# A change to a kernel

A Trainium2 kernel in raw Bass for eight cores. Each change is traced through the code before it is run; then its result is given, and at the end why.

## The inputs

From the reference program:

~~~python
D_MODEL = 1024
BATCH = 1
SEQ = 512
DEPTH = 1
N_META = 16
N_HEADS = 16
N_KV_HEADS = 4
HEAD_DIM = 64
Q_GROUP = N_HEADS // N_KV_HEADS
WINDOW = 128
BLOCK = 128
SSM_WIDTH = D_MODEL // 2
SSM_GROUP_CH = 16
SSM_GROUPS = SSM_WIDTH // SSM_GROUP_CH
SSM_STATE = 64
N_DIR = 2
DT_MIN = 1e-3
DT_MAX = 1e-1
D_FF = 2816
EPS = 1e-6
NEG = -1e30
ATTN_Q = N_HEADS * HEAD_DIM
ATTN_KV = N_KV_HEADS * HEAD_DIM
SPLITS = [ATTN_Q, ATTN_Q + ATTN_KV, ATTN_Q + 2 * ATTN_KV,
          ATTN_Q + 2 * ATTN_KV + SSM_WIDTH,
          ATTN_Q + 2 * ATTN_KV + SSM_WIDTH + D_MODEL]
IN_COLS = ATTN_Q + 2 * ATTN_KV + SSM_WIDTH + 2 * D_MODEL
kernel_name = "hybrid_s5_swa_macaron_encoder"
~~~

The reference program's inputs, by name, type and shape, before any split over the cores:

~~~text
x: float32 [1, 512, 1024]
meta_tokens: float32 [16, 1024]
ffn1_norm: float32 [1, 1024]
ffn1_w_gate: float32 [1, 1024, 2816]
ffn1_w_up: float32 [1, 1024, 2816]
ffn1_w_down: float32 [1, 2816, 1024]
mix_norm: float32 [1, 1024]
w_in: float32 [1, 1024, 4096]
ssm_lam_re: float32 [1, 2, 32, 64]
ssm_lam_im: float32 [1, 2, 32, 64]
ssm_log_dt: float32 [1, 2, 32]
ssm_b_re: float32 [1, 2, 32, 64, 16]
ssm_b_im: float32 [1, 2, 32, 64, 16]
ssm_c_re: float32 [1, 2, 32, 16, 64]
ssm_c_im: float32 [1, 2, 32, 16, 64]
ssm_d: float32 [1, 512]
ssm_w_glu: float32 [1, 512, 512]
attn_sink: float32 [1, 16]
w_branch_ssm: float32 [1, 512, 1024]
w_branch_attn: float32 [1, 1024, 1024]
w_out: float32 [1, 1024, 1024]
ffn2_norm: float32 [1, 1024]
ffn2_w_gate: float32 [1, 1024, 2816]
ffn2_w_up: float32 [1, 1024, 2816]
ffn2_w_down: float32 [1, 2816, 1024]
final_norm: float32 [1024]
~~~

## The kernel

This version passes the check below. Parts that the changes do not touch are left out, as marked.

~~~python
import math
from contextlib import ExitStack
import numpy as np
import concourse.bass as bass
from concourse import mybir
F32 = mybir.dt.float32
F32R = mybir.dt.float32r
ALU = mybir.AluOpType
ACT = mybir.ActivationFunctionType
AX = mybir.AxisListType
CORES = 8
P = 128
D = 1024
KD = D // P
SEQ, META = 512, 16
T = META + SEQ
# ... lines 17 to 19 left out
REST = T - FULL * P
FF = 2816
KF = FF // P
FH = KF // 2
HALF = T // 2
EPS = 1e-6
HALVES = [slice(0, KD // 2), slice(KD // 2, KD)]
HEADS, KVH, DH, QG = 16, 4, 64, 4
WINDOW = 128
AHEAD = OWN + WINDOW
BLOCKS = (T - WINDOW - AHEAD) // OWN + 1
# ... lines 31 to 33 left out
GROUPS, STATE, CH = 32, 64, 16
SSM = GROUPS * CH
KS = SSM // P
GB = P // CH
CHUNK = 8
NCH = T // CHUNK
OCH = OWN // CHUNK
PCH = 72
COL_Q, COL_K, COL_V = 0, HEADS * DH, (HEADS + KVH) * DH
COL_U = (HEADS + 2 * KVH) * DH
COL_GS = COL_U + SSM
COL_GA = COL_GS + D
GELU_CUBIC = 0.044715
GELU_SCALE = GELU_CUBIC * 2.0 * math.sqrt(2.0 / math.pi)
# ... lines 48 to 58 stand in the diff
def c_down(half, m):
    return half * (FH + KD) + FH + m
C_U = 2 * (FH + KD)
C_K = C_U + 2
C_V = C_K + 1
C_Q = C_V + 1
C_GATE = C_Q + 4
C_GLU = C_GATE + 8
C_BA = C_GLU + 1
# ... lines 68 to 76 left out
ACC_BANK = [2, 3, 3, 3, 3, 3, 3, 1, 2, 3, 0, 1, 2] + [j % 2 for j in range(UP2)] + [2, 3]
TR_BANK = [4, 4, 3, 3, 3, 3, 5, 6, 7, 6, 7, 4, 5] + [4 + j % 2 for j in range(UP2)] + [6, 7]
BLOCK_END = ([C_Q + 2 * n + 1 for n in range(6)] + [C_GLU, C_BA + 1, C_BA + 3, C_BS, C_BS + 1, C_OUT + 2, C_OUT + 3]
             + [C_UP2 + 2 * j + 1 for j in range(UP2)] + [C_END - 1] * 2)
# ... lines 81 to 86 stand in the diff
S_HI = S_ADDED + ADDED
S_X = S_HI + 2
S_MORE = S_X + 1
S_SCAN = S_MORE + 2
# ... lines 91 to 97 stand in the diff
    free = {n: OPENED.get(n, n - SLOTS) for n in range(N_SLOTS)}
    for c in range(C_END):
        n = min(range(SLOTS if c < C_Q else N_SLOTS), key=lambda n: free[n])
        assert free[n] < c
        slot.append(n)
        before.append(last.get(n, OPENED[n] if n in (S_HI, S_HI + 1, S_X) else None))
# ... lines 104 to 106 left out
DIST_AFTER = BEFORE.index(C_V)
# ... lines 108 to 112 left out
class Chain:
    def __init__(self, eng, sem):
        self.eng, self.sem, self.n = eng, sem, 0
    def __call__(self, ins):
        self.n += 1
        ins.then_inc(self.sem, 1)
        self.eng.wait_ge(self.sem, self.n)
def after(eng, sem, n):
    if n > 0:
        eng.wait_ge(sem, n)
def build(nc, tokens, key_distance, ssm_mask, ffn1_norm, ffn1_w_gate, ffn1_w_up, ffn1_w_down, mix_norm, w_in,
# ... lines 124 to 126 left out
    with ExitStack() as ctx:
        def sb(name, shape, dt=F32, stack=ctx):
            return stack.enter_context(nc.sbuf_tensor(name, shape, dt))
# ... lines 130 to 147 left out
        dist_area = over_x(T)
# ... lines 149 to 153 left out
        u_own = over_x(GROUPS, OCH)
        row_pick = over_x(4, OCH)
        group_pick = over_x(4)
        with ExitStack() as s0:
            ring = sb("ring", [P, SLOTS, CW], stack=s0)
        ring_lo = sb("ring_lo", [P, SLOTS, CW], F32R)
        with ExitStack() as s0:
            wh = sb("wh", [P, 2, CW], F32R, s0)
        wh_slot = sb("wh_slot", [P, 2, CW])
        ident = sb("ident", [P, P])
# ... lines 164 to 166 left out
        dskip = sb("dskip", [P, KS])
        own_group = sb("own_group", [P, GB, CH])
        rstd_b = sb("rstd_b", [P, T])
        rcol = sb("rcol", [P, FULL + 3])
        var = sb("var", [P, FULL + 1])
        expo = sb("expo", [P, 1])
        first_copy = sb("first_copy", [P, 1])
# ... lines 174 to 179 stand in the diff
        ssum, sq = sums[:, 0:T], sums[:, T:2 * T]
        phase = sums[:].rearrange("p (q g k) -> p q g k", q=2, g=GB)
        diag = sb("diag", [P, FULL + 1, P])
        rk = diag[0:1, 0, :]
        raw_row = diag[:].rearrange("p t n -> p (t n)")
        c_raw = raw_row[:, 0:2 * P].rearrange("p (q n) -> p q n", q=2)
# ... lines 186 to 220 stand in the diff
            sin_ = sb("sin_", [P, 2, 2, GB, NCH], stack=s2)
            tu = sb("tu", [P, 2, 2, GB, OCH], stack=s2)
            sx = sb("sx", [P, 2, 2, GB, OCH], stack=s2)
            kT = sb("kT", [P, 2, T], stack=s2)
            vt = sb("vt", [P, KTILES, KVH * DH], stack=s2)
            mx = sb("mx", [P, TILES], stack=s2)
            negm = sb("negm", [P, TILES], stack=s2)
            sk = sb("sk", [P, TILES], stack=s2)
# ... lines 229 to 238 stand in the diff
            sig = sb("sig", [P, KS, OWN], stack=s2)
            ysf = sb("ysf", [P, KS, OWN], stack=s2)
            mg = sb("mg", [P, 2, 2, KD // 2, OWN], stack=s2)
            sqo = sb("sqo", [P, KD, OWN], stack=s2)
            yas = sb("yas", [P, KD, OWN], stack=s2)
            f1 = sb("f1", [P, 2, 4 * OWN], stack=s2)
            ssq_o = sb("ssq_o", [P, OWN], stack=s2)
# ... lines 246 to 256 stand in the diff
        toep_dram = nc.dram_tensor("toep_kept", [KS, CHUNK, CH, GB, P], F32, kind="Internal").ap()
        u_dram = nc.dram_tensor("u_regroup", [KS, GB, CH, CHUNK, NCH], F32, kind="Internal").ap()
        x_loaded = [sem("x_loaded0"), sem("x_loaded1")]
# ... lines 260 to 264 left out
        w_hi, w_lo, chunk_done = sem("w_hi"), sem("w_lo"), sem("chunk_done")
# ... lines 266 to 271 left out
        (ssm_in, ct_mm, ct_ev, bb_ready, w1t_ready, w1t_mm, w1_ev, phase_ready, kernels_ready, lag_mm, lag_ev,
         krow_mm, krow_ev, lag0_ready, w1_kept, cp_kept, phase_kept, toep_kept) = (sem(n) for n in (
            "ssm_in", "ct_mm", "ct_ev", "bb_ready", "w1t_ready", "w1t_mm", "w1_ev", "phase_ready", "kernels_ready",
            "lag_mm", "lag_ev", "krow_mm", "krow_ev", "lag0_ready", "w1_kept", "cp_kept", "phase_kept", "toep_kept"))
# ... lines 276 to 278 left out
        w1_in, cp_in, toep_in, phase_in = ([sem(f"{n}{par}") for par in (0, 1)] for n in (
            "w1_in", "cp_in", "toep_in", "phase_in"))
        decay_ready = sem("decay_ready")
        (sin_mm, sin_ev, sx_ready, u_own_ready, y_mm, y_rows, y_turned, y_ev, gelu_arg, gelu_exp, z_ready, picks_made
# ... lines 283 to 290 left out
        own = [{k: sem(f"own_{k}_{n}") for k in ("sq_ready", "ssq_mm", "var_ready", "rstd_ready", "xn_ready")}
# ... lines 292 to 295 left out
        F, B = slice(0, STATE), slice(STATE, P)
        def tile(t):
            return slice(t * P, min((t + 1) * P, T))
# ... lines 299 to 314 left out
        def key_pieces(row):
            blocks = row[..., AHEAD:AHEAD + BLOCKS * OWN].rearrange("p (b n) -> p b n", n=OWN)[:, :, 0:META]
            return row[..., 0:AHEAD], blocks, row[..., T - WINDOW:T]
        def of_keys(row):
            blocks = row[..., AHEAD:KEYS - WINDOW].rearrange("p (b n) -> p b n", n=META)
            return row[..., 0:AHEAD], blocks, row[..., KEYS - WINDOW:KEYS]
# ... lines 321 to 340 stand in the diff
            return ring_lo[:, SLOT[c]]
        def value_at(t):
            return (4 + t // 2, t % 2 * KVH * DH)
# ... lines 344 to 348 left out
        def _(sp):
            def weight_chunk(c, parts, first_half=None):
                if BEFORE[c] is not None:
                    sp.wait_ge(chunk_done, BEFORE[c] + 1)
                elif S_ADDED <= SLOT[c] < S_HI:
                    all_kept(sp)
                elif S_MORE <= SLOT[c] < S_SCAN:
                    sp.wait_ge(sin_mm, 2 * KS)
                elif S_SCAN <= SLOT[c] < S_KEYS:
                    sp.wait_ge(y_mm, KS)
                elif SLOT[c] == S_KEYS:
                    sp.wait_ge(pv_mm, TILES)
                if first_half is not None:
                    sp.dma_start(*first_half).then_inc(half_loaded, 16)
                for dst, src in parts:
                    sp.dma_start(dst, src).then_inc(w_loaded[SLOT[c]], LOAD // len(parts))
                if c == DIST_AFTER:
                    for b in (0, 1):
                        for dst, src in zip(of_keys(dist[b * OWN:(b + 1) * OWN, :]), key_pieces(key_distance)):
                            sp.dma_start(dst, src).then_inc(dist_in, 16)
            def cols_of(c, first, n, w, k0, nk, col):
                return (raw(c)[:, first:first + nk * n].rearrange("p (k n) -> p k n", k=nk),
                        kview(w)[:, k0:k0 + nk, col:col + n])
            for half in (0, 1):
                cols = slice(half * D // 2, (half + 1) * D // 2)
                sp.dma_start(x_nat[0:REST, FULL, cols], tokens[FULL * P:T, cols]).then_inc(x_loaded[half], 16)
                sp.dma_start(x_nat[:, 0:FULL, cols], tokens[0:FULL * P, cols].rearrange("(t p) n -> p t n", p=P)
                             ).then_inc(x_loaded[half], 16)
            for half in (0, 1):
                for f in range(half * FH, (half + 1) * FH):
                    c = c_up(f)
                    parts = [cols_of(c, 0, P, ffn1_w_gate[0], 0, KD, f * P),
                             cols_of(c, KD * P, P, ffn1_w_up[0], 0, KD, f * P)]
                    if c == 0:
                        weight_chunk(c, parts[1:], parts[0])
                    else:
                        weight_chunk(c, parts)
                for m in range(KD):
                    c = c_down(half, m)
# ... lines 388 to 402 stand in the diff
                    c = C_BA + 2 * n + a
                    weight_chunk(c, [cols_of(c, 0, 512, w_branch_attn[0], 4 * a, 4, n * 512)])
            for n in (0, 1):
                c = C_BS + n
                weight_chunk(c, [cols_of(c, 0, 512, w_branch_ssm[0], 0, KS, n * 512)])
            for k in (0, 1):
                for n in (0, 1):
                    c = C_OUT + 2 * k + n
                    weight_chunk(c, [cols_of(c, 0, 512, w_out[0], 4 * k, 4, n * 512)])
            for j in range(UP2 - 1):
                for k in (0, 1):
                    c = C_UP2 + 2 * j + k
                    weight_chunk(c, [cols_of(c, 0, 512, (ffn2_w_gate[0], ffn2_w_up[0])[j % 2], 4 * k, 4, j // 2 * 512)])
            for k in (0, 1):
                c = C_UP2 + 2 * (UP2 - 1) + k
                rows = raw(c).rearrange("p (k q n) -> p k q n", k=4, q=2)
                weight_chunk(c, [(rows[:, :, q, :], kview(w)[:, 4 * k:4 * k + 4, WIDE * 512:FF])
                                 for q, w in enumerate((ffn2_w_gate[0], ffn2_w_up[0]))])
            for j in range(KF // 2):
                c = C_DOWN2 + j
                if c < C_END - 1:
                    weight_chunk(c, [cols_of(c, 0, D, ffn2_w_down[0], 2 * j, 2, 0)])
                else:
                    weight_chunk(c, [cols_of(c, D, D, ffn2_w_down[0], 2 * j + 1, 1, 0)],
                                 cols_of(c, 0, D, ffn2_w_down[0], 2 * j, 1, 0))
            for h, part in enumerate(HALVES):
                sp.wait_ge(own[1]["xn_ready"], h + 1)
# ... lines 430 to 432 left out
        def _(pool):
# ... lines 434 to 460 left out
            step(pool.memset(ident[:], 0.0))
            step(pool.affine_select(out=ident[:], in_=ident[:], compare_op=ALU.not_equal, fill=1.0, base=0,
# ... lines 463 to 471 left out
            step(pool.affine_select(out=own_group[:], in_=own_group[:], compare_op=ALU.is_ge, fill=0.0, base=0,
                                    pattern=[[-CH, GB], [0, CH]], channel_multiplier=1))
            step(pool.affine_select(out=own_group[:], in_=own_group[:], compare_op=ALU.is_ge, fill=0.0, base=CH - 1,
                                    pattern=[[CH, GB], [0, CH]], channel_multiplier=-1))
# ... lines 476 to 480 left out
            pool.tensor_copy(lam_raw[:, 2], dt_raw.unsqueeze(2).to_broadcast([GROUPS, 2, STATE])
# ... lines 482 to 484 left out
                pool.tensor_tensor(rcol[:, 0:FULL + 1], var[:], expo[:].to_broadcast([P, FULL + 1]), ALU.pow
                                   ).then_inc(norms[n]["rcol_ready"], 1)
            def state_params(i):
# ... lines 488 to 499 stand in the diff
                pool.wait_ge(norms[0]["sum_ready"], k + 1)
                pool.tensor_tensor(ssum, ssum, t1[:, k % 2], ALU.add).then_inc(norms[0]["sum_ready"], 1)
            token_rstd(0)
# ... lines 503 to 521 left out
            ts(tn(M0), tn(A_), 0.35, ALU.is_le)
            ts(tn(M1), tn(A_), -0.35, ALU.is_ge)
            tt(tn(M0), tn(M0), tn(M1), ALU.mult)
            ts(tn(M1), tn(M0), -1.0, ALU.mult, 1.0, ALU.add)
# ... lines 526 to 534 left out
            tt(tn(LBR), tn(ER), tn(COS), ALU.mult)
            tt(tn(LBI), tn(ER), tn(SINR), ALU.mult)
            tt(tn(X_), tn(E1), tn(COS), ALU.mult)
            tt(tn(X_), tn(X_), tn(COSM1), ALU.add)
            tt(tn(DEN), tn(LR), tn(LR), ALU.mult)
            tt(tn(M0), tn(LI), tn(LI), ALU.mult)
            tt(tn(DEN), tn(DEN), tn(M0), ALU.add)
            tt(tn(CR), tn(X_), tn(LR), ALU.mult)
            tt(tn(M0), tn(LBI), tn(LI), ALU.mult)
            tt(tn(CR), tn(CR), tn(M0), ALU.add)
            tt(tn(CI), tn(LBI), tn(LR), ALU.mult)
            tt(tn(M0), tn(X_), tn(LI), ALU.mult)
            tt(tn(CI), tn(CI), tn(M0), ALU.subtract)
            tt(tn(R8), tn(ER), tn(ER), ALU.mult)
            tt(tn(R8), tn(R8), tn(R8), ALU.mult)
            tt(tn(R8), tn(R8), tn(R8), ALU.mult)
            powers(PW, tn(LBR), tn(LBI))
            u1, u2, tmp2 = [tn(COS), tn(SINR)], [tn(X_), tn(U2I)], [tn(M0), tn(M1)]
# ... lines 553 to 556 left out
            powers(UA, tn(UB + 8), tn(UB + 17))
            pool.sem_inc(powers_ready, 1)
            for i in range(KS):
                if i + 1 < KS:
                    pool.wait_ge(ct_mm, i + 1)
# ... lines 562 to 577 stand in the diff
                after(pool, sx_ready, i - 1)
                step(pool.tensor_copy(decay[:, par],
                                      prm[:, R8, i * GB:(i + 1) * GB].unsqueeze(2).to_broadcast([P, GB, NCH])))
# ... lines 581 to 611 stand in the diff
            spread_decay(3)
            output_kernels_in(2)
            output_kernels_in(3)
            for s in own:
# ... lines 616 to 618 left out
        def _(pe):
            def chunk_ready(c):
                if c < C_Q:
# ... lines 622 to 625 left out
            def half_of(k):
                return slice(k % 2 * OWN, (k % 2 + 1) * OWN)
            def stand(bank, c, t0, nk, x_hi, x_lo, ready=None, from_k=0, beside=None):
                for k in range(nk):
                    if ready is not None:
                        pe.wait_ge(ready, from_k + k + 1)
                    cols = slice((t0 + k) * P, (t0 + k + 1) * P)
                    for n, (w, xt) in enumerate(((hi(c), x_hi), (hi(c), x_lo), (left(c), x_hi))):
                        for a in (0, 1):
                            ins = pe.matmul(PS[:, bank + a, 0:HALF], w[:, cols],
# ... lines 636 to 654 left out
            def sum_squares(n):
                s = norms[n]
                pe.wait_ge(s["sum_ready"], KD + 1)
                for t in range(FULL + 1):
                    cols = tile(t)
# ... lines 660 to 669 left out
            def ssm_evacuated(c):
                for i, stage in ssm_slots(c):
                    if stage == 0:
                        pe.wait_ge(ct_ev, i + 1)
                    if stage == 4:
                        pe.wait_ge(w1_ev, 2 * i + 2)
# ... lines 676 to 699 left out
            def ssm_lags(c, h):
                banks = ssm_banks(c)
                for i, stage in ssm_slots(c):
                    if stage != 6:
                        continue
                    if h == 0:
                        pe.wait_ge(kernels_ready, i + 1)
# ... lines 707 to 716 left out
            def up_chunk(f):
# ... lines 718 to 758 left out
                stand(4 * b + 2, c, KD, KD, xh, xl, beside=beside).then_inc(chunk_done, 1)
            def down_chunk(half, m):
# ... lines 761 to 775 left out
                stand(down_bank(half, m), c, 0, FH, gh, gl, gl_ready if m == 0 else None, half * FH, beside
                      ).then_inc(chunk_done, 1)
# ... lines 778 to 797 left out
            for j in (0, 1):
                c = C_U + j
                chunk_ready(c)
                for t in (0, 1):
# ... lines 802 to 805 left out
                    stand(2 * bt, c, t * KD, KD, xh, xl, norms[1]["xl_ready"] if bt == 0 else None
                          ).then_inc(chunk_done if t else u_mm, 1)
# ... lines 808 to 813 left out
            for a in (0, 1):
                pe.wait_ge(u_ready, a + 1)
                stand(2 * a, C_K, a * KD, KD, xh, xl).then_inc(chunk_done if a else k_mm, 1)
            nv = KVH * DH
            def value_tile(t):
                bank, o = value_at(t)
                back = slice(T - WINDOW, T)
                of_hi, of_lo = ((xh[:, :, 0:P], xl[:, :, 0:P]), xk, (xh[:, :, back], xl[:, :, back]))[t]
                for k in range(KD):
                    for n, (xt, w) in enumerate(((of_hi, hi(C_V)), (of_hi, left(C_V)), (of_lo, hi(C_V)))):
# ... lines 824 to 830 left out
            def own_chunk(n, k):
                c = C_Q + 2 * n + k
                chunk_ready(c)
                if k == 0:
                    if n == 1:
                        pe.wait_ge(v_ready, 1)
                    if n == 2:
                        pe.wait_ge(ev_ready, B_Q + 2)
                    after(pe, gates_ev, n - 2)
# ... lines 840 to 857 stand in the diff
                    four = slice(4 * h, 4 * h + 4)
                    q = 2 * par + h
# ... lines 860 to 866 stand in the diff
            def turn_y(n):
                pe.wait_ge(y_rows, n + 1)
                for t in range(CHUNK):
                    for h in (0, 1):
                        o = PS[h * OWN:(h + 1) * OWN, 5, n * P:(n + 1) * P].rearrange("p (r t k) -> p r t k", r=2, t=CHUNK)
                        ins = pe.matmul(o[:, :, t, :], y_row[:, n, t * 4 * CH:(t + 1) * 4 * CH], row_pick[:, h::2, :],
                                        start=True, stop=True)
                ins.then_inc(y_turned, 1)
            def scores(t):
                a, b, rp = t // 4, t // 2 % 2, t % 2
                part = slice(b * DH, (b + 1) * DH)
                if t == 0:
                    pe.wait_ge(sin_ev, 6 * KS)
                after(pe, biased, t - 3)
# ... lines 881 to 884 left out
            def turn_probs(t):
                pe.wait_ge(p_ready, t + 1)
                after(pe, pt_act, t)
                for j in range(KTILES):
                    ins = pe.transpose(PS[:, 2, tile(j)], sc[:, t % 3, tile(j)], ident[:])
                ins.then_inc(t_mm, 1)
            def values(t):
# ... lines 892 to 894 left out
                for j in range(KTILES):
                    for r in (0, 1):
                        own = slice(r * OWN, (r + 1) * OWN)
# ... lines 898 to 900 left out
            pe.wait_ge(u_ready, KS)
# ... lines 902 to 910 left out
            ins.then_inc(chunk_done, 1)
# ... lines 912 to 940 left out
            for t in range(TILES):
# ... lines 942 to 951 left out
                if t == TILES - 2:
# ... lines 953 to 955 left out
                    stream(ACC_BANK[B_GLU], C_GLU, lambda j: z[:, j * OWN:(j + 1) * OWN], KS, True, True
                           ).then_inc(chunk_done, 1)
# ... lines 958 to 962 left out
            for n in (0, 1):
                b = B_BA + n
                for a in (0, 1):
                    c = C_BA + 2 * n + a
                    chunk_ready(c)
                    stream(ACC_BANK[b], c, lambda j: yas[:, a * QG + j, :], QG, a == 0, a == 1).then_inc(chunk_done, 1)
# ... lines 969 to 971 left out
            for n in (0, 1):
                b = B_BS + n
                chunk_ready(C_BS + n)
                stream(ACC_BANK[b], C_BS + n, lambda j: ysf[:, j, :], KS, True, True).then_inc(chunk_done, 1)
# ... lines 976 to 978 left out
            for k in (0, 1):
                pe.wait_ge(mg_ready, k + 1)
                for n in (0, 1):
                    c = C_OUT + 2 * k + n
                    chunk_ready(c)
                    stream(ACC_BANK[B_OUT + n], c, lambda j: mg[:, k, 0, j, :], 4, k == 0, k == 1,
                           B_OUT if k == 1 and n == 1 else None).then_inc(chunk_done, 1)
# ... lines 986 to 988 left out
            def up_sum_squares():
                pe.wait_ge(own[0]["sq_ready"], 1)
                for a in (0, 1):
                    ins = pe.matmul(PS[a * OWN:(a + 1) * OWN, 5, 0:1], ssq_o[:], ones[:, 0:1], start=True, stop=True)
                ins.then_inc(own[0]["ssq_mm"], 1)
# ... lines 994 to 999 left out
            for j in range(UP2):
                b = B_UP2 + j
                for k in (0, 1):
# ... lines 1003 to 1006 left out
                    if j == 0:
                        pe.wait_ge(own[0]["xn_ready"], k + 1)
                    stream(ACC_BANK[b], c, lambda i: xn[:, 4 * k + i, :], 4, k == 0, k == 1).then_inc(chunk_done, 1)
# ... lines 1010 to 1017 left out
            for j in range(KF // 2 - 1):
# ... lines 1019 to 1023 left out
                ins.then_inc(chunk_done, 1)
# ... lines 1025 to 1033 left out
            down_part(last, 1, 1).then_inc(chunk_done, 1)
            for n in (0, 1):
                turn(B_DOWN2 + n)
            for h, part in enumerate(HALVES):
                pe.wait_ge(own[1]["sq_ready"], h + 1)
                for k in range(part.start, part.stop):
                    ins = pe.matmul(PS[0:OWN, 5, 0:1], sqo[:, k, :], ones[:, 0:1], start=k == 0, stop=k == KD - 1)
            ins.then_inc(own[1]["ssq_mm"], 1)
            pe.wait_ge(own[1]["rstd_ready"], 1)
# ... lines 1043 to 1045 left out
        def _(act):
# ... lines 1047 to 1052 left out
            def evacuate(b):
                if b == B_DOWN2:
                    act.wait_ge(down2_half, 1)
                else:
                    act.wait_ge(chunk_done, BLOCK_END[b] + 1)
                after(act, tr_mm, b - 1)
# ... lines 1059 to 1071 left out
            def rstd_out(n):
                act.wait_ge(norms[n]["bcast_mm"], 1)
                act.activation(rstd_b[:, 0:FULL * P], PS[:, 6, :], ACT.Copy)
                act.activation(rstd_b[:, FULL * P:T], PS[:, 7, 0:REST], ACT.Copy).then_inc(norms[n]["rstd_ready"], 1)
            def ssm_kernels(c, stages):
                banks = ssm_banks(c)
                for i, stage in ssm_slots(c):
                    if stage not in stages:
                        continue
                    if stage == 0:
                        act.wait_ge(ct_mm, i + 1)
                        after(act, lag_mm, i)
                        act.activation(cT[:].rearrange("p a n -> p (a n)"), PS[:, banks[1], 0:2 * P], ACT.Copy
# ... lines 1085 to 1103 stand in the diff
            def late_constants():
                with nc.allow_non_contiguous_dma("gains and parameters, a few KB"):
                    for n, g in enumerate((mix_norm[0], ffn2_norm[0], final_norm)):
                        act.dma_start(gains[:, n + 1, :], g.rearrange("(k p) -> p k", p=P)).then_inc(const_loaded, 16)
                    act.wait_ge(consts_made, 1)
                    act.dma_start(dskip[:], ssm_d[0].rearrange("(b p) -> p b", p=P)).then_inc(const_loaded, 16)
# ... lines 1110 to 1114 left out
            def up_step(f):
# ... lines 1116 to 1118 left out
                if f == 0:
                    act.wait_ge(lam_tr, 1)
                    act.activation(prm[:, LR:LI + 1].rearrange("p q g -> p (q g)"), PS[:, 5, 0:2 * GROUPS], ACT.Copy)
                    act.activation(tn(DT), PS[:, 5, 2 * GROUPS:3 * GROUPS], ACT.Exp).then_inc(act_small_done, 1)
# ... lines 1123 to 1130 left out
                if f == FH:
                    act.wait_ge(chunk_done, c_down(0, KD - 1) + 1)
# ... lines 1133 to 1148 left out
            for k in range(KD):
# ... lines 1150 to 1155 left out
                if k == 6:
                    act.wait_ge(w_loaded[SLOT[0]], LOAD)
                    act.activation(hi(0)[:, KD * P:CW], raw(0)[:, KD * P:CW], ACT.Copy).then_inc(w_hi, 1)
            for k in (KD - 2, KD - 1):
                norm_square(0, k)
            for half in (0, 1):
                for f in range(half * FH, (half + 1) * FH):
                    up_step(f)
                    if f == 1:
# ... lines 1165 to 1168 left out
                        act.activation(tn(SINR), tn(R_), ACT.Sin).then_inc(act_small_done, 1)
# ... lines 1170 to 1175 left out
            def regroup_in(later):
                gs = slice(GB, GROUPS) if later else slice(0, GB)
                act.wait_ge(u_out[later], 16 * (KS - 1) if later else 16)
                for s in range(CHUNK):
                    act.dma_start(U[s * CH:(s + 1) * CH, gs, :],
                                  u_dram.rearrange("b g c s k -> s c (b g) k")[s][:, gs, :]).then_inc(u_in[later], 16)
# ... lines 1182 to 1192 left out
            def state_inputs(i):
                after(act, sx_ready, i - 1)
                for ri, bank in ((0, 6), (1, 0)):
                    act.wait_ge(sin_mm, 2 * i + ri + 1)
# ... lines 1197 to 1200 left out
                    act.activation(dst(F, slice(0, NCH - OCH)), src(F)[:, :, :, OCH:NCH], ACT.Copy).then_inc(sin_ev, 1)
                    act.activation(dst(F, slice(NCH - OCH, NCH)), src(F)[:, :, :, 0:OCH], ACT.Copy).then_inc(sin_ev, 1)
                    act.activation(dst(B, slice(None, None, -1)), src(B), ACT.Copy).then_inc(sin_ev, 1)
# ... lines 1204 to 1224 left out
            def values_out():
                act.wait_ge(rk_mm, 1)
                act.wait_ge(chunk_done, C_V + 1)
# ... lines 1228 to 1252 left out
            act.activation(y1[:], PS[:, 5, 0:KS * OWN], ACT.Copy).then_inc(y_ev, 1)
            act.activation(arg[:], PS[:, 5, 0:KS * OWN], ACT.Square).then_inc(y_ev, 1)
# ... lines 1255 to 1272 left out
            act.activation(sig[:].rearrange("p b n -> p (b n)"), PS[:, 5, KS * OWN:2 * KS * OWN], ACT.Sigmoid).then_inc(glu_sig, 1)
# ... lines 1274 to 1284 left out
        def _(ve):
            link = Chain(ve, dve_chain)
# ... lines 1287 to 1322 left out
            def token_diag(n):
                s = norms[n]
                ve.wait_ge(s["rcol_ready"], 1)
                for t in range(FULL):
                    ve.tensor_scalar(diag[:, t, :], ident[:], rcol[:, t:t + 1], None, ALU.mult)
                ve.tensor_scalar(diag[0:REST, FULL, 0:REST], ident[0:REST, 0:REST], rcol[0:REST, FULL:FULL + 1], None,
                                 ALU.mult).then_inc(s["diag_ready"], 1)
            big = [P, GB // 2, CHUNK, CH]
            def table(k):
                return [prm[:, k + 9 * q:k + 9 * q + 9] for q in (0, 1)]
            def ssm_setup():
# ... lines 1334 to 1336 left out
                link(ve.reciprocal(prm[:, DEN], prm[:, DEN]))
                tt(prm[:, CR], prm[:, CR], prm[:, DEN], ALU.mult)
                tt(prm[:, CI], prm[:, CI], prm[:, DEN], ALU.mult)
                pw = table(PW)
                for q in (0, 1):
                    for dst, part, order in ((cpw, F, slice(1, 9)), (cpw, B, slice(8, 0, -1)),
                                             (bpw, F, slice(7, None, -1)), (bpw, B, slice(0, 8))):
                        ins = ve.tensor_copy(dst[part, q].rearrange("p g i -> p i g"), pw[q][part, order])
                link(ins)
# ... lines 1346 to 1352 stand in the diff
                cmul([bb[:, 0], bb[:, 1]], coef, [b_raw[:, 0], b_raw[:, 1]],
                     [tmp[:, q, 0:P].rearrange("p (g c) -> p g c", g=GB) for q in (0, 1)])
                link(ve.tensor_scalar(bb[:, 2], bb[:, 1], -1.0, None, ALU.mult))
                for dr, part in enumerate((B, F)):
                    for ri in (0, 1):
                        ins = ve.tensor_copy(bb_apart[part, ri, :, dr, :], bb[part, 2 * ri])
# ... lines 1359 to 1373 stand in the diff
                cmul([phase[:, q].rearrange("p g (j l) -> p g j l", l=8) for q in (0, 1)],
                     [ua[q][:, :, gs].rearrange("p j g -> p g j").unsqueeze(3).to_broadcast(es) for q in (0, 1)],
                     [ub[q][:, 0:8, gs].rearrange("p l g -> p g l").unsqueeze(2).to_broadcast(es) for q in (0, 1)],
                     [tmp[:, q].rearrange("p (g j l) -> p g j l", g=GB, l=8) for q in (0, 1)])
                for q in (0, 1):
                    ins = ve.tensor_tensor(phase[:, q, :, 0:NCH], phase[:, q, :, 0:NCH],
# ... lines 1380 to 1386 stand in the diff
                cmul([kern[:, 0, halves[h]], kern[:, 1, halves[h]]],
                     [bpw[:, q, groups(i, h)].unsqueeze(3).to_broadcast(big) for q in (0, 1)],
                     [bb[:, q, halves[h]].unsqueeze(2).to_broadcast(big) for q in (0, 1)], t4)
                if h == 1:
                    ve.sem_inc(w1t_ready, 1)
            def output_kernels(i, h):
# ... lines 1393 to 1395 left out
                cmul([kern[:, 0, halves[h]], kern[:, 1, halves[h]]],
                     [cpw[:, q, groups(i, h)].unsqueeze(3).to_broadcast(big) for q in (0, 1)],
                     [cT[:, q].rearrange("p (g c) -> p g c", g=GB)[:, halves[h]].unsqueeze(2).to_broadcast(big)
                      for q in (0, 1)], t4)
                if h == 1:
                    ve.sem_inc(kernels_ready, 1)
# ... lines 1402 to 1417 left out
            def up_step(f):
# ... lines 1419 to 1433 left out
                ve.wait_ge(chunk_done, c + 1)
# ... lines 1435 to 1443 left out
            def down_step(half, m):
# ... lines 1445 to 1447 left out
                ve.wait_ge(chunk_done, c + 1)
# ... lines 1449 to 1478 left out
            for half in (0, 1):
                for f in range(half * FH, (half + 1) * FH):
                    up_step(f)
                if half == 1:
                    ve.wait_ge(phase_kept, 16 * KS)
# ... lines 1484 to 1502 left out
            ve.wait_ge(chunk_done, C_U + 1)
# ... lines 1504 to 1514 left out
            ve.wait_ge(chunk_done, C_U + 2)
# ... lines 1516 to 1520 left out
            for a in (0, 1):
                if a:
                    ve.wait_ge(chunk_done, C_K + 1)
# ... lines 1524 to 1527 left out
            def scan(i):
                par = i % 2
                ve.wait_ge(sin_ev, 6 * (i + 1))
                ve.wait_ge(phase_in[par], 16 * (i // 2 + 1))
# ... lines 1532 to 1549 left out
            for i in range(KS):
                scan(i)
                if i == 0:
                    ve.wait_ge(chunk_done, C_V + 1)
# ... lines 1554 to 1606 left out
            def own_var(n, tokens_in):
                ve.wait_ge(own[n]["ssq_mm"], 1)
                ve.tensor_scalar(var_o[0:tokens_in], PS[0:tokens_in, 5, 0:1], 1.0 / D, EPS, ALU.mult, ALU.add
                                 ).then_inc(own[n]["var_ready"], 1)
            for h, part in enumerate(HALVES):
# ... lines 1612 to 1614 left out
                own_gained(0, part).then_inc(own[0]["xn_ready"], 1)
            link(ve.tensor_tensor(sqo[:], h_own[:], h_own[:], ALU.mult))
            ve.tensor_reduce(ssq_o[:], sqo[:].rearrange("p k n -> p n k"), AX.X, ALU.add).then_inc(own[0]["sq_ready"], 1)
# ... lines 1618 to 1625 left out
            def evacuate(j):
                b = B_UP2 + j
                ve.wait_ge(chunk_done, BLOCK_END[b] + 1)
                ve.wait_ge(tr_mm, b - 1)
                ve.wait_ge(own[0]["rstd_ready"], 1)
# ... lines 1631 to 1636 left out
            for h, part in enumerate(HALVES):
# ... lines 1638 to 1641 left out
                ve.tensor_tensor(sqo[:, part], h_own[:, part], h_own[:, part], ALU.mult).then_inc(own[1]["sq_ready"], 1)
# ... lines 1643 to 1646 left out
            for part in HALVES:
                ve.tensor_tensor(xn[:, part], xn[:, part], PS[:, 4, 0:OWN].unsqueeze(1).to_broadcast([P, KD // 2, OWN]),
                                 ALU.mult).then_inc(own[1]["xn_ready"], 1)
# ... lines 1650 to 1665 left out
def kernel(**inputs):
# ... lines 1667 to 1679 left out
    args = [nc.dram_tensor(name, a.shape, _mybir.dt.from_np(a.dtype), kind="ExternalInput").ap()
            for name, a in maps[0].items()]
    args.append(nc.dram_tensor("out_own", (KD, P, OWN), F32, kind="ExternalOutput").ap())
# ... lines 1683 to 1686 left out
~~~

## The check

Each version is built for the chip and then run in the instruction-level simulator with its race detector on. The run must end, and the outputs must be finite and agree with the reference within bounds. A version can fail by a data race, a semaphore race, a deadlock, NaN or inf, wrong values, a read of memory that it has not written, or a refusal by the build. The simulator fills memory that was never written with NaN and refuses most reads of bytes that still belong to an earlier tile. The race detector takes semaphore waits and drains, with what follows from them, as order. Queue order serves between TensorE's matmuls and transposes, except in the row-tile case below; on another engine it does not order a compute instruction's write after an earlier compute instruction's read, whatever the distance. It also counts as data races, when nothing orders them, two engines on one PSUM bank and 32-partition quadrant, reads included; two matmuls from different row tiles of one tiling mode into one bank and quadrant; and two Pool instructions in which different Q7 cores both read or both write the same 16 partitions, the cores being counted from each operand's start partition. A wait on an engine's compute instruction covers its earlier compute instructions. Most reads of SBUF or PSUM bytes last written under another tensor's name are refused, padding included.

## Change 1, to the kernel above

~~~diff
--- before.py
+++ after.py
@@ -48,11 +48,11 @@
 EXP_RANGE = 87.0
 CW = 2048
 LOAD = 32
-SLOTS, ADDED, MORE = 4, 2, 6
+SLOTS, ADDED, MORE = 4, 3, 6
 TILES = HEADS // 2
 PW, UB, UA = 0, 18, 36
 LR, LI, DT, A_, TH, NR, R_, RH, AC, E1, EXPA, SINH, COSM1, ER = range(UA, UA + 14)
-CR, CI, R8, LBR, LBI, X_, DEN, COS, SINR, M0, M1, U2I = range(UA + 18, UA + 30)
+CR, CI, LBR, LBI, X_, DEN, COS, SINR, M0, M1, U2I, R8 = range(UA + 18, UA + 30)
 PRM_ROWS = 66
 def c_up(f):
     return (f // FH) * (FH + KD) + f % FH
@@ -81,6 +81,7 @@
 Y_BANK = [5, 2]
 TR_COL = [0, 256, 0, 0, 0, 0, 256, 256, 256, 0, 0, 0, 0] + [0] * UP2 + [0, 0]
 SSM_AT, SSM_STAGES = 6, 7
+MADE = [*range(1, KS), 0]
 def ssm_slots(c):
     return [(i, c - SSM_AT - SSM_STAGES * i) for i in range(KS) if 0 <= c - SSM_AT - SSM_STAGES * i <= SSM_STAGES]
 S_ADDED = SLOTS
@@ -91,7 +92,7 @@
 S_KEYS = S_MORE + MORE + 1
 N_SLOTS = S_KEYS + 1
 OPENED = {S_HI: C_K, S_HI + 1: C_V, S_X: C_V, S_KEYS: C_GLU,
-          **{n: C_U - 1 for n in range(S_ADDED, S_HI)}, **{n: C_Q + 7 for n in range(S_MORE, S_SCAN)},
+          **{n: C_U - 4 for n in range(S_ADDED, S_HI)}, **{n: C_Q + 7 for n in range(S_MORE, S_SCAN)},
           **{n: C_Q + 9 for n in range(S_SCAN, S_KEYS)}}
 def slots():
     slot, before, last = [], [], {}
@@ -174,6 +175,7 @@
         negslope = sb("negslope", [P, TILES])
         negsink = sb("negsink", [P, TILES])
         prm = sb("prm", [P, PRM_ROWS, GROUPS])
+        prm_slot = prm[:, 0:2 * GROUPS].rearrange("p r g -> p (r g)")
         mask = sb("mask", [P, NCH])
         h_own = sb("h_own", [P, KD, OWN])
         sums = sb("sums", [P, 2 * GB * PCH])
@@ -186,35 +188,38 @@
         b_raw = raw_row[:, 2 * P:4 * P].rearrange("p (q g c) -> p q g c", q=2, g=GB)
         PS = ctx.enter_context(nc.psum_tensor("PS", [P, 8, 512], F32))
         with ExitStack() as s1:
+            w1 = sb("w1", [P, 2, GB, P], stack=s1)
+            kern = sb("kern", [P, 2, GB, CHUNK, CH], stack=s1)
             hT = sb("hT", [P, KD, T], stack=s1)
             gh = sb("gh", [P, FH, T], F32R, s1)
             gl = sb("gl", [P, FH, T], F32R, s1)
             t1 = sb("t1", [P, 2, T], stack=s1)
             t2 = sb("t2", [P, 2, T], stack=s1)
-            kern = sb("kern", [P, 2, GB, CHUNK, CH], stack=s1)
-            w1 = sb("w1", [P, 2, GB, P], stack=s1)
             bb = sb("bb", [P, 3, GB, CH], stack=s1)
             bb_apart = sb("bb_apart", [P, 2, GB, 2, CH], stack=s1)
             cT = sb("cT", [P, 2, P], stack=s1)
             cpw = sb("cpw", [P, 2, GROUPS, CHUNK], stack=s1)
             bpw = sb("bpw", [P, 2, GROUPS, CHUNK], stack=s1)
             tmp = sb("tmp", [P, 2, GB * PCH], stack=s1)
+            lag_row = sb("lag_row", [P, 3 * P + 15 * CH], stack=s1)
         with ExitStack() as s1:
-            sb("hT_again", [P, KD, T], stack=s1)
+            sb("to_gh", [P, 4 * GB * P + KD * T], stack=s1)
             x_nat = sb("x_nat", [P, FULL + 1, D], stack=s1)
         w1_row = w1[:].rearrange("p q g n -> p (q g n)")
-        lags, lag0, krow = w1_row[:, 0:2 * P], w1_row[:, 2 * P:3 * P], w1_row[:, 3 * P:3 * P + 15 * CH]
+        lags, lag0, krow = lag_row[:, 0:2 * P], lag_row[:, 2 * P:3 * P], lag_row[:, 3 * P:3 * P + 15 * CH]
         kern_row = kern[:].rearrange("p q g s c -> p (q g s c)")
         lam_raw = kern_row[0:GROUPS, 0:3 * P].rearrange("g (q d p) -> g q d p", q=3, d=2)
         dt_raw = kern_row[0:GROUPS, 3 * P:3 * P + 2]
         power_tmp = [kern_row[:, (4 + q) * P:(5 + q) * P] for q in (0, 1)]
         with ExitStack() as s2:
+            w1b = [sb("w1b_0", [P, 2, GB, P], stack=s2)]
+            cpb = [sb("cpb_0", [P, 2, GB, P], stack=s2)]
             scan_tmp = sb("scan_tmp", [P, 4, GB, NCH], stack=s2)
             ta, tb = scan_tmp[:, 0:2], scan_tmp[:, 2:4]
             uT = scan_tmp[:].rearrange("p q g k -> p (q g k)").rearrange("p (b s k) -> p b s k", b=KS, s=CHUNK)
             U = sb("U", [P, GROUPS, NCH], stack=s2)
-            w1b = sb("w1b", [P, 2, 2, GB, P], stack=s2)
-            cpb = sb("cpb", [P, 2, 2, GB, P], stack=s2)
+            w1b.append(sb("w1b_1", [P, 2, GB, P], stack=s2))
+            cpb.append(sb("cpb_1", [P, 2, GB, P], stack=s2))
             toep = sb("toep", [P, 2, GB, P], stack=s2)
             eb = sb("eb", [P, 2, 2, GB, PCH], stack=s2)
             decay = sb("decay", [P, 2, GB, NCH], stack=s2)
@@ -229,10 +234,11 @@
             rs = sb("rs", [P, TILES], stack=s2)
             den = sb("den", [P, TILES], stack=s2)
         with ExitStack() as s2:
-            sb("to_toep", [P, 4 * GB * NCH + GROUPS * NCH + 8 * GB * P], stack=s2)
+            sb("to_sin", [P, 8 * GB * NCH + 10 * GB * P + 4 * GB * PCH + 2 * GB * NCH], stack=s2)
             xk = [sb(f"xk_{n}", [P, KD, P], F32R, s2) for n in ("hi", "lo")]
         xo = sums[:, 0:KD * OWN].rearrange("p (k n) -> p k n", k=KD)
         with ExitStack() as s2:
+            more_in = sb("more_in", [P, 2, CW], stack=s2)
             y1 = sb("y1", [P, KS * OWN], stack=s2)
             arg = sb("arg", [P, KS * OWN], stack=s2)
             z = sb("z", [P, KS * OWN], stack=s2)
@@ -246,11 +252,11 @@
             var_o = sb("var_o", [P, 1], stack=s2)
             rstd_o = sb("rstd_o", [P, 1], stack=s2)
             sb("to_w1b", [P, 2 * GROUPS * NCH - 3920], stack=s2)
-            more = sb("more", [P, MORE + 1, CW], stack=s2)
+            more = sb("more", [P, MORE - 1, CW], stack=s2)
             ggs = sb("ggs", [P, KF, OWN], stack=s2)
             sb("to_kT", [P, 480], stack=s2)
             keys_slot = sb("keys_slot", [P, CW], stack=s2)
-            added = sb("added", [P, ADDED, CW], stack=s2)
+            added = sb("added", [P, ADDED - 1, CW], stack=s2)
         w1_dram = nc.dram_tensor("w1_kept", [KS, P, 2 * GB * P], F32, kind="Internal").ap()
         cp_dram = nc.dram_tensor("cp_kept", [KS, P, 2 * GB * P], F32, kind="Internal").ap()
         phase_dram = nc.dram_tensor("phase_kept", [KS, P, 2 * GB * PCH], F32, kind="Internal").ap()
@@ -321,20 +327,22 @@
         def words(c):
             return FH * P if c < C_U and c % (FH + KD) >= FH else CW
         def all_kept(eng):
-            for s in (w1_kept, cp_kept, phase_kept):
-                eng.wait_ge(s, 16 * KS)
+            for s, n in ((w1_kept, KS - 1), (cp_kept, KS - 1), (phase_kept, KS)):
+                eng.wait_ge(s, 16 * n)
             eng.wait_ge(toep_kept, 16 * CHUNK * KS)
         def raw(c):
             n = SLOT[c]
             if n < S_ADDED:
                 return ring[:, n]
             if n < S_HI:
-                return added[:, n - S_ADDED]
+                return added[:, n - S_ADDED] if n < S_HI - 1 else prm_slot
             if n < S_X:
                 return wh_slot[:, n - S_HI]
             if n < S_MORE:
                 return x_slot[:]
-            return more[:, n - S_MORE] if n < S_KEYS else keys_slot[:]
+            if n == S_KEYS:
+                return keys_slot[:]
+            return more_in[:, (n - S_MORE) // 2] if n in (S_MORE, S_SCAN) else more[:, n - S_MORE - (1 if n < S_SCAN else 2)]
         def hi(c):
             return wh[:, c % 2]
         def left(c):
@@ -388,15 +396,20 @@
                     weight_chunk(c, [cols_of(c, 0, P, ffn1_w_down[0], half * FH, 6, m * P),
                                      cols_of(c, 6 * P, P, ffn1_w_down[0], half * FH + 6, FH - 6, m * P)])
             win = w_in[0]
+            def own_weights(c):
+                n, k = (c - C_Q) // 2, (c - C_Q) % 2
+                weight_chunk(c, [cols_of(c, 0, 512, win, 4 * k, 4, (COL_Q, COL_Q + 512, COL_GS, COL_GS + 512, COL_GA,
+                                                                   COL_GA + 512)[n])])
             for j in (0, 1):
                 c = C_U + j
                 weight_chunk(c, [cols_of(c, t * KD * P, P, win, 0, KD, COL_U + (2 * j + t) * P) for t in (0, 1)])
+                if j == 0:
+                    for c in range(C_Q, C_Q + ADDED):
+                        own_weights(c)
             weight_chunk(C_K, [cols_of(C_K, a * KD * P, P, win, 0, KD, COL_K + a * P) for a in (0, 1)])
             weight_chunk(C_V, [cols_of(C_V, 0, KVH * DH, win, 0, KD, COL_V)])
-            for n, cols in enumerate((COL_Q, COL_Q + 512, COL_GS, COL_GS + 512, COL_GA, COL_GA + 512)):
-                for k in (0, 1):
-                    c = C_Q + 2 * n + k
-                    weight_chunk(c, [cols_of(c, 0, 512, win, 4 * k, 4, cols)])
+            for c in range(C_Q + ADDED, C_GLU):
+                own_weights(c)
             weight_chunk(C_GLU, [cols_of(C_GLU, 0, SSM, ssm_w_glu[0], 0, KS, 0)])
             for n in (0, 1):
                 for a in (0, 1):
@@ -488,12 +501,12 @@
                 for ri, c_par in enumerate((ssm_c_re, ssm_c_im)):
                     for dr in (0, 1):
                         pool.dma_start(c_raw[:, ri, dr * STATE:(dr + 1) * STATE],
-                                       c_par[0, dr].rearrange("g c p -> (g c) p")[i * P:(i + 1) * P, :]
+                                       c_par[0, dr].rearrange("g c p -> (g c) p")[MADE[i] * P:(MADE[i] + 1) * P, :]
                                        ).then_inc(ssm_in, 16)
                 for ri, b_par in enumerate((ssm_b_re, ssm_b_im)):
                     for dr in (0, 1):
                         pool.dma_start(b_raw[dr * STATE:(dr + 1) * STATE, ri],
-                                       b_par[0, dr].rearrange("g p c -> p g c")[:, i * GB:(i + 1) * GB, :]
+                                       b_par[0, dr].rearrange("g p c -> p g c")[:, MADE[i] * GB:(MADE[i] + 1) * GB, :]
                                        ).then_inc(ssm_in, 16)
             for k in range(KD):
                 pool.wait_ge(norms[0]["sq_ready"], k + 1)
@@ -562,16 +575,17 @@
                     pool.wait_ge(bb_ready, i + 1)
                     state_params(i + 1)
                 pool.wait_ge(phase_ready, i + 1)
-                pool.dma_start(phase_dram[i], sums[:]).then_inc(phase_kept, 16)
-                pool.wait_ge(w1_ev, 2 * i + 2)
-                pool.dma_start(w1_dram[i], w1_row).then_inc(w1_kept, 16)
-                pool.wait_ge(kernels_ready, i + 1)
-                pool.dma_start(cp_dram[i], kern_row).then_inc(cp_kept, 16)
+                pool.dma_start(phase_dram[MADE[i]], sums[:]).then_inc(phase_kept, 16)
+                if i < KS - 1:
+                    pool.wait_ge(w1_ev, 2 * i + 2)
+                    pool.dma_start(w1_dram[MADE[i]], w1_row).then_inc(w1_kept, 16)
+                    pool.wait_ge(kernels_ready, i + 1)
+                    pool.dma_start(cp_dram[MADE[i]], kern_row).then_inc(cp_kept, 16)
                 pool.wait_ge(krow_ev, 2 * i + 2)
                 pool.wait_ge(lag0_ready, i + 1)
                 for s in range(CHUNK):
                     c0 = (CHUNK - 1 - s) * CH
-                    pool.dma_start(toep_dram[i, s].rearrange("c g n -> g c n"), krow[:, c0:c0 + P]
+                    pool.dma_start(toep_dram[MADE[i], s].rearrange("c g n -> g c n"), krow[:, c0:c0 + P]
                                    ).then_inc(toep_kept, 16)
             def spread_decay(i):
                 par = i % 2
@@ -581,31 +595,31 @@
                 pool.memset(decay[:, par, :, 0:1], 0.0).then_inc(decay_ready, 1)
             def input_kernel_in(i):
                 after(pool, sin_mm, 2 * i - 2)
-                pool.dma_start(w1b[:, i % 2].rearrange("p q g n -> p (q g n)"), w1_dram[i]).then_inc(w1_in[i % 2], 16)
+                pool.dma_start(w1b[i % 2][:].rearrange("p q g n -> p (q g n)"), w1_dram[i]).then_inc(w1_in[i % 2], 16)
             def phases_in(i):
                 after(pool, sx_ready, i - 1)
                 pool.dma_start(eb[:, i % 2].rearrange("p q g k -> p (q g k)"), phase_dram[i]).then_inc(phase_in[i % 2], 16)
             def output_kernels_in(i):
                 after(pool, y_mm, i - 1)
-                pool.dma_start(cpb[:, i % 2].rearrange("p q g n -> p (q g n)"), cp_dram[i]).then_inc(cp_in[i % 2], 16)
+                if i:
+                    pool.dma_start(cpb[i % 2][:].rearrange("p q g n -> p (q g n)"), cp_dram[i]).then_inc(cp_in[i % 2], 16)
                 pool.dma_start(toep[:, i % 2], toep_dram[i].rearrange("s c g n -> (s c) g n")).then_inc(toep_in[i % 2], 16)
             token_rstd(1)
             pool.wait_ge(chunk_done, C_U)
             all_kept(pool)
+            phases_in(0)
+            input_kernel_in(1)
+            output_kernels_in(0)
+            phases_in(1)
+            output_kernels_in(1)
             spread_decay(0)
             spread_decay(1)
-            input_kernel_in(0)
-            phases_in(0)
+            pool.wait_ge(chunk_done, C_V + 1)
             for s in u_in:
                 pool.wait_ge(s, 16 * CHUNK)
-            input_kernel_in(1)
-            phases_in(1)
-            pool.wait_ge(chunk_done, C_V + 1)
-            output_kernels_in(0)
+            pool.tensor_copy(u_own, U[:, :, 0:OCH]).then_inc(u_own_ready, 1)
             input_kernel_in(2)
-            output_kernels_in(1)
             input_kernel_in(3)
-            pool.tensor_copy(u_own, U[:, :, 0:OCH]).then_inc(u_own_ready, 1)
             phases_in(2)
             spread_decay(2)
             phases_in(3)
@@ -840,18 +854,18 @@
                 stream(ACC_BANK[B_Q + n], c, lambda j: xo[:, 4 * k + j, :], 4, k == 0, k == 1).then_inc(chunk_done, 1)
             def ssm_input(i):
                 par = i % 2
-                pe.wait_ge(w1_in[par], 16 * (i // 2 + 1))
+                after(pe, w1_in[par], 16 * ((i + 1) // 2))
                 pe.wait_ge(u_in[min(i, 1)], 16 * CHUNK)
                 after(pe, sin_ev, 6 * i)
                 for ri, bank in ((0, 6), (1, 0)):
                     for g in range(GB):
                         ins = pe.matmul(PS[:, bank + g // 4, (g % 4) * NCH:(g % 4 + 1) * NCH],
-                                        w1b[:, par, ri, g, :], U[:, i * GB + g, :], start=True, stop=True)
+                                        w1b[par][:, ri, g, :], U[:, i * GB + g, :], start=True, stop=True)
                     ins.then_inc(sin_mm, 1)
             def ssm_output(i):
                 par = i % 2
                 pe.wait_ge(sx_ready, i + 1)
-                pe.wait_ge(cp_in[par], 16 * (i // 2 + 1))
+                after(pe, cp_in[par], 16 * ((i + 1) // 2))
                 pe.wait_ge(toep_in[par], 16 * (i // 2 + 1))
                 pe.wait_ge(u_own_ready, 1)
                 for h in (0, 1):
@@ -860,7 +874,7 @@
                     o = PS[q * 32:(q + 1) * 32, Y_BANK[i // 2], :]
                     for ri in (0, 1):
                         pe.matmul(o, sx[:, par, ri, four, :].rearrange("p g k -> p (g k)"),
-                                  cpb[:, par, ri, four, :].rearrange("p g n -> p (g n)"), start=ri == 0, stop=False)
+                                  cpb[par][:, ri, four, :].rearrange("p g n -> p (g n)"), start=ri == 0, stop=False)
                     ins = pe.matmul(o, u_own[:, i * GB + 4 * h:i * GB + 4 * h + 4, :].rearrange("p g k -> p (g k)"),
                                     toep[:, par, four, :].rearrange("p g n -> p (g n)"), start=False, stop=True)
                 ins.then_inc(y_mm, 1)
@@ -1085,19 +1099,20 @@
                                        ).then_inc(ct_ev, 1)
                     if stage == 4:
                         act.wait_ge(w1t_mm, i + 1)
-                        after(act, toep_kept, 16 * CHUNK * i)
+                        after(act, w1_kept, 16 * i)
                         for ri in (0, 1):
                             act.activation(w1[:, ri].rearrange("p (a g) n -> p a (g n)", a=2),
                                            PS[:, banks[2 * ri]:banks[2 * ri] + 2, :], ACT.Copy).then_inc(w1_ev, 1)
                     if stage == 6:
                         act.wait_ge(lag_mm, i + 1)
-                        act.wait_ge(w1_kept, 16 * (i + 1))
+                        after(act, lag0_ready, i)
                         act.activation(lags.rearrange("p (d g c) -> p d g c", d=2, g=GB),
                                        PS[:, banks[0], 0:2 * P].rearrange("p (g d c) -> p d g c", g=GB, d=2), ACT.Copy
                                        ).then_inc(lag_ev, 1)
                         act.activation(lag0, PS[:, banks[1], 0:P], ACT.Copy).then_inc(lag_ev, 1)
                     if stage == 7:
                         act.wait_ge(krow_mm, i + 1)
+                        after(act, toep_kept, 16 * CHUNK * i)
                         for dst, src in ((0, CH), (8 * CH, 9 * CH)):
                             act.activation(krow[:, dst:dst + 7 * CH], PS[:, banks[0], src:src + 7 * CH], ACT.Copy
                                            ).then_inc(krow_ev, 1)
@@ -1346,7 +1361,7 @@
             halves = [slice(h * GB // 2, (h + 1) * GB // 2) for h in (0, 1)]
             t4 = [tmp[:, q, 0:GB * P // 2].rearrange("p (g s c) -> p g s c", g=GB // 2, s=CHUNK) for q in (0, 1)]
             def b_bar(i):
-                gs = slice(i * GB, (i + 1) * GB)
+                gs = slice(MADE[i] * GB, (MADE[i] + 1) * GB)
                 ve.wait_ge(ssm_in, i * 128 + 128)
                 after(ve, lag_mm, i)
                 coef = [prm[:, k, gs].unsqueeze(2).to_broadcast([P, GB, CH]) for k in (CR, CI)]
@@ -1359,15 +1374,16 @@
                 ins.then_inc(bb_ready, 1)
             def own_lag0(i):
                 ve.wait_ge(lag_ev, 2 * i + 2)
+                after(ve, toep_kept, 16 * CHUNK * i)
                 own = tmp[:, 0, 0:P]
                 tt(own, lag0, own_group[:].rearrange("p g c -> p (g c)"), ALU.mult)
-                link(ve.scalar_tensor_tensor(out=own, in0=ident[:], scalar=dskip[:, i:i + 1], in1=own, op0=ALU.mult,
+                link(ve.scalar_tensor_tensor(out=own, in0=ident[:], scalar=dskip[:, MADE[i]:MADE[i] + 1], in1=own, op0=ALU.mult,
                                              op1=ALU.add))
                 ve.tensor_reduce(krow[:, 7 * CH:8 * CH], own.rearrange("p (g c) -> p c g", g=GB), AX.X, ALU.add
                                  ).then_inc(lag0_ready, 1)
                 ve.wait_ge(lag0_ready, i + 1)
             def phases(i):
-                gs = slice(i * GB, (i + 1) * GB)
+                gs = slice(MADE[i] * GB, (MADE[i] + 1) * GB)
                 after(ve, phase_kept, 16 * i)
                 es = [P, GB, PCH // 8, 8]
                 ua, ub = table(UA), table(UB)
@@ -1380,7 +1396,7 @@
                                            mask[:].unsqueeze(1).to_broadcast([P, GB, NCH]), ALU.mult)
                 ins.then_inc(phase_ready, 1)
             def groups(i, h):
-                return slice(i * GB + halves[h].start, i * GB + halves[h].stop)
+                return slice(MADE[i] * GB + halves[h].start, MADE[i] * GB + halves[h].stop)
             def input_kernels(i, h):
                 if h == 0:
                     after(ve, cp_kept, 16 * i)
~~~

### Trace

1. Hunks in the diff's order.
- Constants: `ADDED` 2 to 3. `R8` moves to the end of the second `prm` list.
- `MADE = [1, 2, 3, 0]`, the order in which the SSM blocks are made.
- `OPENED` for the added slots becomes C_U - 4.
- `prm_slot` is a view of `prm`, rows 0 to 63.
- First arena: `w1` and `kern` move to its start; `lag_row` is new; `to_gh` pads `x_nat`; `lags`, `lag0`, `krow` leave `w1`.
- Second arena: `w1b_0` and `cpb_0` come first, `w1b_1` and `cpb_1` come after `U`; `xk` moves from `toep` to `sin_`.
- Third arena: `more_in` comes first, `more` has 5 slots, `added` has 2.
- `all_kept`: w1 and cp counts become KS - 1. `raw` gets the new slot map.
- SP loads C_Q..C_Q+2 after C_U.
- Pool: parameter, w1, cp, phase and toep DMAs are indexed by `MADE`; the last w1 and cp saves go; the loads are reordered, and the loads of block 0 into `w1b` and `cpb` go.
- PE: `w1_in` and `cp_in` counts change; the operands become lists.
- ACT: waits of stages 4, 6 and 7. DVE: `MADE` in slices and a `toep_kept` wait.

2. Parameter rows. UA = 36, so CR = 54, U2I = 64 and R8 = 65. `PRM_ROWS` is 66, so R8 fits. `prm_slot` is 64*32 = 2048 words = CW. Would a weight load destroy the decay source? `spread_decay` reads `prm[:, R8, ...]`, row 65, outside the slot. The slot's first load goes through `all_kept(sp)`, whose phase_kept 64 follows the last `phases`, and whose toep_kept 512 follows the last `b_bar` by way of the lags. The slot is the same tensor `prm`, so its name agrees too.

3. Slots. At c = C_Q the added slots have the lowest free value, C_U - 4 = 34, so slots 4, 5 and 6 take C_Q..C_Q+2. With FH + KD = 19, C_U = 38. The last SSM stage falls at c = 6 + 7*3 + 7 = 34. Can SP block what it waits for? Chunks to 38 are issued before `all_kept`, and the SSM stages need none after 35. No cycle.

4. Addresses in words from the arena start. First arena: w1 0, kern 2048, hT 4096, gh 8320, gl 14128, t1 19936, t2 20992, bb 22048, bb_apart 22432, cT 22944, cpw 23200, bpw 23712, tmp 24224, lag_row 25376 to 26000. Third arena: more_in to 4096, the small tiles to 8320 (3920 words were implied by the old `to_w1b`, plus 304), more to 18560, ggs to 19968, the pad to 20448, keys_slot to 22496, added to 26592. Before the change the end was 26592 too, so no space is added there. `added` touches bb_apart and beyond, the SSM scratch, whose use ends before toep_kept is full. Other users of `tmp` may stand in left-out lines.

5. Second arena: w1b_0 0, cpb_0 2048, scan_tmp 4096, U 6208, w1b_1 8320, cpb_1 10368, toep 12416, eb 14464, decay 16768, sin_ 17824. `to_sin` = 4224 + 10240 + 2304 + 1056 = 17824, which agrees. The early DMAs into w1b_1, toep and eb cover gh and gl; `pool.wait_ge(chunk_done, C_U)` stands before them, and covers chunk 37, the last down chunk. That closes them. `xk`, 17824 to 19872, now lies under `sin_`. ACT writes `sin_` after `sin_mm`; whether PE issues `ssm_input(0)` after the value tiles is in left-out lines. This stays open as a possible race.

6. Making, first trip i = 0 (block 1): `after(act, w1_kept, 0)` passes at once. Middle, i = 2 (block 3): the w1 write waits for 32, two saves. Last, i = 3 (block 0): 48, and three saves are issued under `if i < KS - 1`. `input_kernels(3, 0)` waits cp_kept 48, also reached. `all_kept` asks 48, 48, 64 and 512, all reached. `krow` at stage 7 waits toep_kept 128*i; `own_lag0` likewise. `lags` wait for lag0_ready i, and ACT has already passed krow_mm of the earlier trip. No deadlock and no overwrite here.

7. Load counts. `w1b[0]` receives only block 2: w1_in[0] reaches 16. PE for i = 0 asks 16*((0+1)//2) = 0, i = 1 asks 16, i = 2 asks 16, i = 3 asks 32 on parity 1. Parity 1 gets blocks 1 and 3. The counts agree. `cp_in` follows the same pattern, with `if i:` skipping block 0. `toep_in` still asks 16 for i = 0, and that load is kept.

8. Who writes `w1b_0` before `ssm_input(0)`? The matmul reads `w1b[par][:, ri, g, :]` with par = 0, tensor `w1b_0`. `input_kernel_in(0)` is gone, and `after(pe, w1_in[0], 0)` emits no wait. The next write to `w1b_0` is `input_kernel_in(2)`, after sin_mm 2, so after this read. The bytes at 0 to 2047 were last written by `act.activation(w1[:, ri]...)` under the name `w1`, a separate allocation in `s1`. The values are right: i = 3 made block 0 and the layouts [P,2,GB,P] match. But the check refuses such a read of bytes last written under another tensor's name. `w1b_0` comes from its own `sb(...)`, not from a view of `w1`, unlike `prm_slot`.

9. Same question for `cpb_0`: `ssm_output(0)` reads `cpb[0]`, and the bytes were written by DVE as `kern`. `output_kernels_in(0)` only loads toep. This is a second refused read, later.

10. Is an ordering fault also present in the hand-over? PE waited w1_ev 8 in `ssm_evacuated`, so the w1 writes are ordered before `ssm_input(0)`, and kernels_ready 4 in `ssm_lags` orders kern. Ordering is sound; only the name fails. Slot S_MORE (`more_in[0]`) waits sin_mm 8 and S_SCAN (`more_in[1]`) waits y_mm 4, both after the last readers of w1b_0 and cpb_0.

11. Weighing: the arithmetic, the counts and the deadlock checks close. The `xk` and `sin_` overlap is only possible, and would come after `sin_mm`, which `ssm_input(0)` itself raises. The read of `w1b_0` happens on every schedule and before that. The forecast is a refused read of another tile's bytes at the first SSM input matmul.

Verdict before the run: it reads memory that it has not written, or goes out of bounds (chance of passing: 8 in 100).

### Result

The version read memory that it had not written, or went out of bounds.

~~~text
RuntimeError: Attempt to read data for sbuf tensor w1b_0 (id: 48) accessed memory that's potentially conflicting with
  - w1 (line 130, 
~~~

## Trying a fix

Step 8 found it: the message's w1b_0 (id 48) and w1 are its two names, and the message is cut after "line 130,". Step 9's cpb_0 and kern make the same slip. Block 0 must be read through w1 and kern themselves; reloading it would undo the hand-over.

~~~diff
--- before.py
+++ after.py
@@ -213,6 +213,7 @@
         power_tmp = [kern_row[:, (4 + q) * P:(5 + q) * P] for q in (0, 1)]
         with ExitStack() as s2:
-            w1b = [sb("w1b_0", [P, 2, GB, P], stack=s2)]
-            cpb = [sb("cpb_0", [P, 2, GB, P], stack=s2)]
+            w1b = [w1]
+            cpb = [kern[:].rearrange("p q g s c -> p q g (s c)")]
+            sb("to_scan_tmp", [P, 4 * GB * P], stack=s2)
             scan_tmp = sb("scan_tmp", [P, 4, GB, NCH], stack=s2)
             ta, tb = scan_tmp[:, 0:2], scan_tmp[:, 2:4]
@@ -220,5 +221,5 @@
             U = sb("U", [P, GROUPS, NCH], stack=s2)
             w1b.append(sb("w1b_1", [P, 2, GB, P], stack=s2))
-            cpb.append(sb("cpb_1", [P, 2, GB, P], stack=s2))
+            cpb.append(sb("cpb_1", [P, 2, GB, P], stack=s2)[:])
             toep = sb("toep", [P, 2, GB, P], stack=s2)
             eb = sb("eb", [P, 2, 2, GB, PCH], stack=s2)
@@ -603,5 +604,5 @@
                 after(pool, y_mm, i - 1)
                 if i:
-                    pool.dma_start(cpb[i % 2][:].rearrange("p q g n -> p (q g n)"), cp_dram[i]).then_inc(cp_in[i % 2], 16)
+                    pool.dma_start(cpb[i % 2].rearrange("p q g n -> p (q g n)"), cp_dram[i]).then_inc(cp_in[i % 2], 16)
                 pool.dma_start(toep[:, i % 2], toep_dram[i].rearrange("s c g n -> (s c) g n")).then_inc(toep_in[i % 2], 16)
             token_rstd(1)
~~~

Block 0 is written and read under one name, and the later load of block 2 goes to that name too. The pad of 4096 words keeps every address, so no space is added, and no wait or count changes. The view of kern merges adjacent dimensions of 8 and 16 into 128. The remaining risk is a fault the refusal hid, such as xk under sin_, whose order rests on left-out lines. A pass is likely. Chance of passing: 80 in 100.

The patched version passed the check.

The pass confirms that reading block 0 through `w1` and a view of `kern` ends the refusal, and no other fault shows; the patched version was not run on a chip. The patch only quiets the check: addresses, instructions, waits and counts stay as they were, so the program does the same. It adds no order and gives up no part of the change. The `kern` hunks were not tested alone. The forecast's doubt about `xk` rested on left-out lines.

## Why change 1 failed

The deciding rule is the check's own: most reads of bytes last written under another tensor's name are refused, even where address, layout and order agree. Before the change, `input_kernel_in(0)` and `output_kernels_in(0)` loaded block 0 by DMA under the names that PE then read.

From the printed code, a chip would not be harmed, since the hand-over is ordered by PE's waits, `w1_ev` at 8 and `kernels_ready` at 4. The failing version was not run on a chip.

The trace in hindsight. Step 8 decided it, and the run bears it out. Step 9's refusal was never seen in a run, since the first one ended it and the patched version reads a view of `kern`. Step 5 left open `xk` under `sin_`, resting on left-out lines; the patched version keeps `xk` at 17824 and passes, so no race is reported there. The same pass settles step 4's doubt about other users of `tmp`. Recounted and agreeing: arena ends 26000 and 26592, added-slot opening 34, last stage 34, counts 48, 48, 64 and 512, and PE waits of 0, 16, 16 and 32.

To carry over. When a change drops a store and reload because the data already lies at the right address, check that the reader uses the writer's tensor or a view of it, and that the surrounding tiles are laid out so that nothing else is written over it before the read.
